# A change to a kernel

A Trainium2 kernel in Tile for eight cores. Each change is traced through the code before it is run; then its result is given, and at the end why.

## The inputs

From the reference program:

~~~python
D_MODEL = 1024
BATCH = 1
SEQ = 1024
DEPTH = 2
N_A = max(1, DEPTH // 2)
N_B = DEPTH - N_A
D_CONV = D_MODEL
CONV_K = 3
N_HEADS = 16
HEAD_DIM = D_MODEL // N_HEADS
D_ATTN = N_HEADS * HEAD_DIM
Q_BLOCK = 128
EPS = 1e-6
kernel_name = "yoco_shortconv_stickbreaking_adaln"
_drawn_inputs = setup_float32
def setup_float32(seed: int = 0) -> dict:
    key = jax.random.key(0)
    ks = jax.random.split(key, 20)
    D = D_MODEL
    nrm = lambda k, shape, s: jax.random.normal(k, shape, jnp.float32) * s
    return {
        "x": nrm(ks[0], (BATCH, SEQ, D), 1.0),
        "c": nrm(ks[1], (BATCH, D), 1.0),
        "a_mod_w": nrm(ks[2], (N_A, D, 3 * D), 0.02),
        "a_mod_b": nrm(ks[3], (N_A, 3 * D), 0.01),
        "a_norm_g": 1.0 + nrm(ks[4], (N_A, D), 0.02),
        "a_w_in": nrm(ks[5], (N_A, D, 4 * D_CONV), D ** -0.5),
        "a_conv_w": nrm(ks[6], (N_A, CONV_K, D_CONV), CONV_K ** -0.5),
        "a_w_out": nrm(ks[7], (N_A, D_CONV, D), D_CONV ** -0.5),
        "kv_mod_w": nrm(ks[8], (D, 2 * D), 0.02),
        "kv_mod_b": nrm(ks[9], (2 * D,), 0.01),
        "kv_norm_g": 1.0 + nrm(ks[10], (D,), 0.02),
        "w_kv": nrm(ks[11], (D, 2 * D_ATTN), D ** -0.5),
        "b_mod_w": nrm(ks[12], (N_B, D, 3 * D), 0.02),
        "b_mod_b": nrm(ks[13], (N_B, 3 * D), 0.01),
        "b_norm_g": 1.0 + nrm(ks[14], (N_B, D), 0.02),
        "b_w_qz": nrm(ks[15], (N_B, D, 2 * D_ATTN), D ** -0.5),
        "b_w_out": nrm(ks[16], (N_B, D_ATTN, D), D_ATTN ** -0.5),
        "final_norm_g": 1.0 + nrm(ks[17], (D,), 0.02),
    }
def setup_float32(seed=0):
    import zlib
    import numpy as np
    out = dict(_drawn_inputs(seed))
    spreads = {}
    factors = {'a_mod_b': 3.91,
     'a_norm_g': 3.72,
     'kv_mod_b': 8.0,
     'kv_norm_g': 8.0,
     'b_mod_b': 8.0,
     'b_norm_g': 8.0,
     'final_norm_g': 2.885}
    for name, (base, spread) in spreads.items():
        noise = np.random.default_rng([zlib.crc32(name.encode()), seed]).standard_normal(out[name].shape)
        drawn = base * np.exp(spread * noise) if base else spread * noise
        out[name] = __import__('jax').numpy.asarray(drawn.astype(out[name].dtype))
    for name, factor in factors.items():
        out[name] = (out[name] * factor).astype(out[name].dtype)
    return out
def setup_inputs():
    return {k: jnp.asarray(v).astype(jnp.bfloat16) for k, v in setup_float32(0).items()}
~~~

## The kernel

This version passes the check below.

~~~python
from concourse import mybir, bass
AF = mybir.ActivationFunctionType
OP = mybir.AluOpType
AX = mybir.AxisListType
bf = mybir.dt.bfloat16
f16 = mybir.dt.float16
f32 = mybir.dt.float32
RG = [list(range(8))]
EPS = 1e-6
def input_shard_spec():
    ax = ("core_a", "core_b", "hbm")
    return {
        "a_mod_w": (None, None, ax),
        "a_mod_b": (None, ax),
        "kv_mod_w": (None, ax),
        "kv_mod_b": (ax,),
        "b_mod_w": (None, None, ax),
        "b_mod_b": (None, ax),
    }
def kernel(tc, ins, outs):
    nc = tc.nc
    ins = {k: t[tuple(slice(None) for _ in t.shape)] for k, t in ins.items()}
    PS = bass.MemoryType.PSUM
    with (
        tc.tile_pool(name="sb", bufs=1) as sb,
        tc.tile_pool(name="wk", bufs=2) as wk,
        tc.tile_pool(name="pbig", bufs=2, space=PS) as pbig,
        tc.tile_pool(name="pt", bufs=2, space=PS) as pt,
        tc.tile_pool(name="pm", bufs=1, space=PS) as pmm,
        tc.manual_schedule(),
    ):
        x = ins["x"][0]
        out = outs[0][0]
        queue = []
        def bulk(dst, src, depth=3):
            d = nc.sync.dma_start(out=dst, in_=src)
            if len(queue) >= depth:
                tc.add_manual_dep(
                    d.ins, queue[-depth].ins.name,
                    mybir.DependencyInfo(mybir.DependencyClass.Sync, mybir.DependencyReason.DATA),
                    reason="bounds the transfers in flight",
                )
            queue.append(d)
            return d
        def rows8(ap):
            return ap.rearrange("(a b) -> a b", b=128)
        def kxn(ap):
            return ap.rearrange("(a p) c -> p a c", p=128)
        warm0 = sb.tile([1, 1], f32, name="warm0")
        nc.vector.memset(warm0[:], 0.0)
        nc.scalar.activation(warm0[:], warm0[:], AF.Silu)
        vecs = sb.tile([32, 128], bf, name="vecs")
        nc.scalar.dma_start(out=vecs[0:8, :], in_=rows8(ins["c"][0]))
        bmod = sb.tile([1, 1024], bf, name="bmod")
        nc.scalar.dma_start(out=bmod[:, 0:384], in_=ins["a_mod_b"])
        nc.scalar.dma_start(out=vecs[8:16, :], in_=rows8(ins["a_norm_g"][0]))
        wam = sb.tile([128, 8, 384], bf, name="wam", tag="s6")
        amw = kxn(ins["a_mod_w"][0])
        for k0, k1 in ((0, 3), (3, 6), (6, 8)):
            bulk(wam[:, k0:k1], amw[:, k0:k1])
        pid = nc.sync.partition_id()
        hh = (pid >> 2).with_bounds(min_val=0, max_val=1)
        g4 = (pid & 3).with_bounds(min_val=0, max_val=3)
        xtt = sb.tile([128, 4, 1024], bf, name="xtt", tag="s8x")
        xh = sb.tile([4, 1024], bf, name="xh")
        def load_x(s, j):
            bulk(xtt[:, 2 * s + j, :], x[bass.ds(hh * 256 + (512 * s + 128 * j), 128), :])
        wins = [sb.tile([128, 8, 2, 256], bf, name=f"win{i}", tag=("s8a", "s8b")[i]) for i in range(2)]
        winv = ins["a_w_in"][0].rearrange("(a p) (g c) -> p a g c", p=128, g=4)
        def load_win(i, j):
            src = (2, 1, 3, 0)[2 * i + j]
            for k0 in (0, 4):
                bulk(wins[i][:, k0:k0 + 4, j], winv[:, k0:k0 + 4, src, bass.ds(g4 * 256, 256)])
        load_x(0, 0)
        load_x(0, 1)
        load_win(0, 0)
        load_win(0, 1)
        load_x(1, 0)
        load_x(1, 1)
        bulk(xh[0:2, :], x[bass.ds(hh * 254, 2), :])
        bulk(xh[2:4, :], x[bass.ds(hh * 256 + 510, 2), :])
        cwr = sb.tile([3, 256], bf, name="cwr")
        bulk(cwr[:], ins["a_conv_w"][0][:, bass.ds(g4 * 256, 256)])
        load_win(1, 0)
        load_win(1, 1)
        wkm = sb.tile([128, 8, 640], bf, name="wkm")
        kmw = kxn(ins["kv_mod_w"])
        bmw = kxn(ins["b_mod_w"][0])
        for k0 in (0, 4):
            bulk(wkm[:, k0:k0 + 4, 0:256], kmw[:, k0:k0 + 4])
        for k0, k1 in ((0, 3), (3, 6), (6, 8)):
            bulk(wkm[:, k0:k1, 256:640], bmw[:, k0:k1])
        xo = sb.tile([128, 1024], bf, name="xo")
        for s in range(4):
            bulk(xo[32 * s:32 * s + 32, :], x[bass.ds(pid * 32 + 256 * s, 32), :])
        wao = sb.tile([128, 8, 1024], bf, name="wao")
        aow = kxn(ins["a_w_out"][0])
        for o in range(4):
            for k0 in (0, 4):
                bulk(wao[:, k0:k0 + 4, o * 256:(o + 1) * 256], aow[:, k0:k0 + 4, o * 256:(o + 1) * 256])
        wp = sb.tile([128, 8, 4, 128], bf, name="wp")
        wqv = ins["b_w_qz"][0].rearrange("(a p) (g c) -> p a g c", p=128, g=2)
        wkv = ins["w_kv"].rearrange("(a p) (g c) -> p a g c", p=128, g=2)
        for g in (2, 0, 3, 1):
            v = wqv[:, :, g] if g < 2 else wkv[:, :, g - 2]
            bulk(wp[:, :, g], v[:, :, bass.ds(pid * 128, 128)])
        wbo = sb.tile([128, 8, 1024], bf, name="wbo")
        for k in range(8):
            bulk(wbo[:, k], ins["b_w_out"][0][k * 128:(k + 1) * 128, :])
        gfin = sb.tile([128, 256], bf, name="gfin")
        for c in range(4):
            bulk(gfin[c * 32:(c + 1) * 32, :], ins["final_norm_g"][c * 256:(c + 1) * 256].unsqueeze(0).broadcast_to([32, 256]))
        ident = sb.tile([128, 128], bf, name="ident")
        nc.gpsimd.memset(ident[:], 0.0)
        nc.gpsimd.affine_select(
            out=ident[:], in_=ident[:], compare_op=OP.not_equal, fill=1.0, base=0,
            pattern=[[-1, 128]], channel_multiplier=1,
        )
        identh = sb.tile([128, 128], f16, name="identh")
        nc.gpsimd.tensor_copy(identh[:], ident[:])
        mneg = sb.tile([128, 128], bf, name="mneg")
        nc.gpsimd.memset(mneg[:], 0.0)
        nc.gpsimd.affine_select(
            out=mneg[:], in_=mneg[:], compare_op=OP.is_ge, fill=-1e30, base=-1,
            pattern=[[-1, 128]], channel_multiplier=1,
        )
        mhalf = sb.tile([128, 1], f32, name="mhalf")
        nc.gpsimd.memset(mhalf[:], -0.5)
        ones = sb.tile([128, 128], f32, name="ones")
        nc.gpsimd.memset(ones[:], 1.0)
        onesq = sb.tile([128, 128], bf, name="onesq")
        nc.gpsimd.memset(onesq[:], 1.0)
        onesb = sb.tile([128, 2], bf, name="onesb")
        nc.gpsimd.memset(onesb[:, 0:1], 1.0)
        nc.gpsimd.memset(onesb[:, 1:2], 0.0)
        zero1 = sb.tile([128, 1], f32, name="zero1")
        nc.gpsimd.memset(zero1[:], 0.0)
        quad = sb.tile([128, 4, 32], f32, name="quad")
        nc.gpsimd.tensor_tensor(quad[:, 0], ident[:, 0:32], ident[:, 32:64], OP.add)
        nc.gpsimd.tensor_tensor(quad[:, 1], ident[:, 64:96], ident[:, 96:128], OP.add)
        nc.gpsimd.tensor_tensor(quad[:, 0], quad[:, 0], quad[:, 1], OP.add)
        for c in range(1, 4):
            nc.gpsimd.tensor_copy(quad[:, c], quad[:, 0])
        idle = sb.tile([128, 512], bf, name="idle")
        nc.gpsimd.memset(idle[:], 0.0)
        def keep_warm(n):
            ps = pmm.tile([128, 512], f32, name="mm")
            for _ in range(n):
                nc.tensor.matmul(ps[:], ident[:], idle[:], start=True, stop=True)
        flags = sb.tile([128, 8], f32, name="flags")
        nc.gpsimd.memset(flags[:, 0:4], 0.0)
        nc.gpsimd.memset(flags[:, 4:8], 1.0)
        def rstd_of(ssq, n, name):
            ms = wk.tile([n, 1], f32, name=f"ms{name}")
            nc.vector.tensor_scalar(ms[:], ssq, 1.0 / 1024, EPS, op0=OP.mult, op1=OP.add)
            r = wk.tile([n, 1], f32, name=f"r{name}")
            nc.gpsimd.tensor_tensor(r[:], ms[:], mhalf[0:n, :], OP.pow)
            return r
        def hilo(src, shape, name):
            hl = sb.tile([*shape, 2], bf, name=name)
            nc.vector.tensor_copy(hl[..., 0], src)
            nc.vector.tensor_tensor(hl[..., 1], src, hl[..., 0], OP.subtract)
            return hl
        def exchange(dst, src, **kw):
            with tc.collective(replica_groups=RG, shared_outs=[dst], sems=1, **kw) as cc:
                (recv,) = cc.sems
                inc = cc.remote_dma_broadcast_einops(dst, src, remote_sem=recv, rearrange="R p S f -> S p R f")
                cc.wait_inc(recv, inc, acquire=[dst])
        def gather(dst, src, **kw):
            with tc.collective(replica_groups=RG, shared_outs=[dst], sems=1, **kw) as cc:
                (recv,) = cc.sems
                inc = cc.remote_dma_broadcast_einops(dst, src, remote_sem=recv, repeat="R p f -> S p R f")
                cc.wait_inc(recv, inc, acquire=[dst])
        vc = sb.tile([128, 38], f32, name="vc")
        keep_warm(8)
        pv = pt.tile([128, 64], bf, name="t")
        nc.tensor.transpose(pv[:, 0:8], vecs[0:8, :], ident[0:8, 0:8])
        sc = sb.tile([128, 8], f32, name="sc")
        nc.scalar.activation(sc[:], pv[:, 0:8], AF.Silu)
        nc.scalar.dma_start(out=vecs[16:24, :], in_=rows8(ins["kv_norm_g"]))
        nc.scalar.dma_start(out=vecs[24:32, :], in_=rows8(ins["b_norm_g"][0]))
        nc.scalar.dma_start(out=bmod[:, 384:640], in_=ins["kv_mod_b"].unsqueeze(0))
        nc.scalar.dma_start(out=bmod[:, 640:1024], in_=ins["b_mod_b"])
        sc2 = hilo(sc[:], [128, 8], "sc2")
        def modulate(w, nblk, boff, name, **kw):
            ps = pt.tile([128, nblk, 2], f32, name="t")
            for j in range(nblk):
                for k in range(8):
                    nc.tensor.matmul(ps[:, j, :], w[:, k, j * 128:(j + 1) * 128], sc2[:, k, :], start=(k == 0), stop=False)
                nc.tensor.matmul(
                    ps[:, j, :], bmod[0:1, boff + j * 128:boff + (j + 1) * 128], onesb[0:1, :], start=False, stop=True
                )
            m = sb.tile([128, nblk], f32, name=name)
            nc.vector.tensor_reduce(m[:], ps[:], axis=AX.X, op=OP.add)
            every = sb.tile([128, 8, nblk], f32, name=name + "_all")
            gather(every[:], m[:], **kw)
            return every
        moda = modulate(wam, 3, 0, "moda")[:].rearrange("p r j -> p (r j)")
        gsa = sb.tile([128, 8], f32, name="gsa")
        sha = moda[:, 0:8]
        gatea = moda[:, 16:24]
        hT = sb.tile([128, 8, 516], bf, name="hT")
        def normed(rows, n):
            junk = wk.tile([n, 1024], bf, name="junk")
            ssq = wk.tile([n, 1], f32, name="ssqx")
            nc.scalar.activation(junk[:], rows, AF.Square, accum_out=ssq[:])
            r = rstd_of(ssq[:], n, "x")
            xn = wk.tile([n, 1024], bf, name="xn")
            nc.vector.tensor_scalar(xn[:], rows, r[:], None, op0=OP.mult)
            return xn
        def modulated(dst, src, k):
            if k % 2:
                nc.scalar.activation(dst, src, AF.Identity, scale=gsa[:, k:k + 1], bias=sha[:, k:k + 1])
            else:
                nc.vector.tensor_scalar(dst, src, gsa[:, k:k + 1], sha[:, k:k + 1], op0=OP.mult, op1=OP.add)
        def transposed_x(p, xn):
            for k in range(8):
                nc.tensor.transpose(p[:, k], xn[:, k * 128:(k + 1) * 128], ident[:])
        xoT = sb.tile([128, 8, 128], bf, name="xoT")
        cwd = sb.tile([128, 6, 128], bf, name="cwd")
        cu = sb.tile([128, 2, 2, 258], bf, name="cu")
        x1T = [sb.tile([128, 8, 64], f32, name=f"x1T{h}") for h in range(2)]
        yrs = [sb.tile([128, 8, 2, 32], bf, name=f"yr{h}") for h in range(2)]
        x1hl = []
        xall = [sb.tile([128, 8, 8, 64], bf, name=f"xall{h}") for h in range(2)]
        def proj_a(ps, i, js, s):
            for cb in range(2):
                for k in range(8):
                    for j in js:
                        nc.tensor.matmul(
                            ps[:, j, cb * 256:cb * 256 + 256], wins[i][:, k, j, cb * 128:cb * 128 + 128],
                            hT[:, k, 4 + s * 256:260 + s * 256], start=(k == 0), stop=(k == 7),
                        )
        fl = sb.tile([128, 1], f32, name="fl")
        def halo():
            ph = pt.tile([128, 2, 2, 4], f32, name="t")
            for j in range(2):
                for cb in range(2):
                    for k in range(8):
                        nc.tensor.matmul(
                            ph[:, j, cb, :], wins[0][:, k, j, cb * 128:cb * 128 + 128], hT[:, k, 0:4],
                            start=(k == 0), stop=(k == 7),
                        )
            uh = sb.tile([128, 2, 4], f32, name="uh")
            nc.vector.tensor_copy(uh[:], ph[:, 0])
            ch = sb.tile([128, 2, 4], f32, name="ch")
            nc.vector.tensor_tensor(ch[:], ph[:, 1], uh[:], OP.mult)
            nc.vector.tensor_scalar(cu[:, 0, :, 0:2], ch[:, :, 0:2], fl[:], None, op0=OP.mult)
            nc.vector.tensor_copy(cu[:, 1, :, 0:2], ch[:, :, 2:4])
        def layer_a1(s):
            p1 = pbig.tile([128, 2, 512], f32, name="big")
            proj_a(p1, 0, (0, 1), s)
            return p1
        def layer_a2(s, p1):
            u = wk.tile([128, 512], f32, name="u")
            nc.scalar.copy(u[:], p1[:, 0])
            nc.vector.tensor_tensor(
                cu[:, s, :, 2:258], p1[:, 1].rearrange("p (a b) -> p a b", a=2), u[:].rearrange("p (a b) -> p a b", a=2), OP.mult
            )
            if s == 0:
                halo()
            p2 = pbig.tile([128, 2, 512], f32, name="big")
            proj_a(p2, 1, (0,), s)
            sz = wk.tile([128, 512], f32, name="sz")
            nc.scalar.activation(sz[:], p2[:, 0], AF.Silu)
            pc = pmm.tile([128, 512], f32, name=("mm", "po")[s])
            for cb in range(2):
                for j in range(3):
                    nc.tensor.matmul(
                        pc[:, cb * 256:cb * 256 + 256], cwd[:, 2 * j + cb], cu[:, s, cb, j:j + 256], start=(j == 0), stop=(j == 2)
                    )
            csz = wk.tile([128, 512], f32, name="csz")
            nc.vector.tensor_tensor(csz[:], pc[:], sz[:], OP.mult)
            proj_a(p2, 1, (1,), s)
            y = wk.tile([128, 8, 2, 32], bf, name="y", tag="k1")
            nc.vector.tensor_tensor(
                y[:], p2[:, 1].rearrange("p (c S t) -> p S c t", c=2, S=8), csz[:].rearrange("p (c S t) -> p S c t", c=2, S=8), OP.mult
            )
            exchange(yrs[s][:].rearrange("p r c t -> p r (c t)"), y[:].rearrange("p r c t -> p r (c t)"))
        def out_a(px, s, o):
            yr = yrs[s]
            for k in range(8):
                nc.tensor.matmul(
                    px[:, o, :], wao[:, k, o * 128:(o + 1) * 128],
                    yr[:].rearrange("p (a g) c t -> p g c a t", a=2)[:, k // 2, k % 2], start=(k == 0), stop=(k == 7)
                )
        def norm_out_a(px, s):
            x1 = x1T[s]
            nc.vector.tensor_tensor(x1[:], px[:], gatea.unsqueeze(2).broadcast_to([128, 8, 64]), OP.mult)
            nc.vector.tensor_tensor(x1[:], x1[:], xoT[:, :, s * 64:(s + 1) * 64], OP.add)
            sq = wk.tile([128, 8, 64], bf, name="sq", tag="k1")
            nc.scalar.activation(sq[:], x1[:], AF.Square)
            pss = pt.tile([64, 1], f32, name="t")
            for k in range(8):
                nc.tensor.matmul(pss[:], sq[:, k, :], onesb[:, 0:1], start=(k == 0), stop=(k == 7))
            r = rstd_of(pss[:], 64, "1")
            dg = wk.tile([64, 64], f32, name="dg")
            nc.vector.tensor_scalar(dg[:], ident[0:64, 0:64], r[:], None, op0=OP.mult)
            prb = pt.tile([128, 64], f32, name="t")
            nc.tensor.matmul(prb[:], ones[0:64, :], dg[:], start=True, stop=True)
            xn1 = wk.tile([128, 8, 64], bf, name="xn1", tag="k1")
            nc.vector.tensor_tensor(xn1[:], x1[:], prb[:].unsqueeze(1).broadcast_to([128, 8, 64]), OP.mult)
            gather(xall[s][:].rearrange("p r k t -> p r (k t)"), xn1[:].rearrange("p k t -> p (k t)"))
            x1hl.append(hilo(x1[:], [128, 8, 64], f"x1hl{s}"))
        keep_warm(4)
        p0 = pbig.tile([128, 8, 256], bf, name="big")
        xn0 = normed(xtt[:, 0, :], 128)
        xn1 = normed(xtt[:, 1, :], 128)
        transposed_x(p0[:, :, 0:128], xn0)
        pv2 = pt.tile([128, 64], bf, name="t")
        nc.tensor.transpose(pv2[:, 0:16], vecs[0:16, :], ident[0:16, 0:16])
        nc.vector.tensor_copy(vc[:, 8:16], pv2[:, 8:16])
        transposed_x(p0[:, :, 128:256], xn1)
        nc.vector.scalar_tensor_tensor(gsa[:], moda[:, 8:16], 1.0, vc[:, 8:16], OP.add, OP.mult)
        for k in range(8):
            modulated(hT[:, k, 4:260], p0[:, k, :], k)
        p1 = layer_a1(0)
        xn2 = normed(xtt[:, 2, :], 128)
        p2 = pt.tile([128, 8, 128], bf, name="t")
        transposed_x(p2, xn2)
        xn3 = normed(xtt[:, 3, :], 128)
        p3 = pt.tile([128, 8, 128], bf, name="t")
        transposed_x(p3, xn3)
        xnh = normed(xh[:], 4)
        for j, p in ((0, p2), (1, p3)):
            for k in range(8):
                dst, src = hT[:, k, 260 + 128 * j:388 + 128 * j], p[:, k, :]
                if k % 3 == 2:
                    nc.scalar.activation(dst, src, AF.Identity, scale=gsa[:, k:k + 1], bias=sha[:, k:k + 1])
                else:
                    nc.vector.tensor_scalar(dst, src, gsa[:, k:k + 1], sha[:, k:k + 1], op0=OP.mult, op1=OP.add)
        ph = pt.tile([128, 8, 4], bf, name="t")
        for k in range(8):
            nc.tensor.transpose(ph[:, k, :], xnh[:, k * 128:(k + 1) * 128], ident[0:4, 0:4])
        hh1 = sb.tile([128, 8, 4], f32, name="hh1")
        nc.vector.tensor_tensor(hh1[:], ph[:], gsa[:].unsqueeze(2).broadcast_to([128, 8, 4]), OP.mult)
        nc.vector.tensor_tensor(hT[:, :, 0:4], hh1[:], sha.unsqueeze(2).broadcast_to([128, 8, 4]), OP.add)
        vid = nc.vector.partition_id()
        nc.vector.tensor_copy(fl[:], flags[:, bass.ds(vid, 1)])
        pv3 = pt.tile([128, 64], bf, name="t")
        for cb in range(2):
            nc.tensor.transpose(pv3[:, cb * 4:cb * 4 + 3], cwr[:, cb * 128:(cb + 1) * 128], ident[0:3, 0:3])
        nc.vector.tensor_copy(vc[:, 32:38].rearrange("p (j c) -> p c j", c=2), pv3[:, 0:8].rearrange("p (c j) -> p c j", c=2)[:, :, 0:3])
        for j in range(6):
            nc.vector.tensor_scalar(cwd[:, j], ident[:], vc[:, 32 + j:33 + j], None, op0=OP.mult)
        layer_a2(0, p1)
        p1 = layer_a1(1)
        layer_a2(1, p1)
        mod2 = modulate(wkm, 5, 384, "mod2", stream="mod2")
        mkv = sb.tile([128, 16], f32, name="mkv")
        mb = sb.tile([128, 24], f32, name="mb")
        gsk = sb.tile([128, 8], f32, name="gsk")
        gsb = sb.tile([128, 8], f32, name="gsb")
        po = pt.tile([128, 8, 128], bf, name="t")
        for k in range(8):
            nc.tensor.transpose(po[:, k, :], xo[:, k * 128:(k + 1) * 128], ident[:])
        nc.scalar.copy(xoT[:], po[:])
        pv4 = pt.tile([128, 64], bf, name="t")
        nc.tensor.transpose(pv4[:, 0:32], vecs[0:32, :], ident[0:32, 0:32])
        nc.vector.tensor_copy(vc[:, 16:32], pv4[:, 16:32])
        nc.vector.tensor_copy(mkv[:].rearrange("p (r j) -> p r j", j=2), mod2[:, :, 0:2])
        nc.vector.tensor_copy(mb[:].rearrange("p (r j) -> p r j", j=3), mod2[:, :, 2:5])
        nc.vector.scalar_tensor_tensor(gsk[:], mkv[:, 8:16], 1.0, vc[:, 16:24], OP.add, OP.mult)
        nc.vector.scalar_tensor_tensor(gsb[:], mb[:, 8:16], 1.0, vc[:, 24:32], OP.add, OP.mult)
        shk = hilo(mkv[:, 0:8], [128, 8], "shk")
        shb = hilo(mb[:, 0:8], [128, 8], "shb")
        pxa = pmm.tile([128, 8, 64], f32, name="mm")
        pxb = pmm.tile([128, 8, 64], f32, name="po")
        for o in range(8):
            out_a(pxa, 0, o)
            if o % 2:
                out_a(pxb, 1, o - 1)
                out_a(pxb, 1, o)
        norm_out_a(pxa, 0)
        norm_out_a(pxb, 1)
        pg = pbig.tile([128, 8, 128], f32, name="big")
        for k in range(8):
            dgk = wk.tile([128, 128], bf, name="dgk")
            nc.vector.tensor_scalar(dgk[:], ident[:], mb[:, 16 + k:17 + k], None, op0=OP.mult)
            nc.tensor.matmul(pg[:, k, :], onesq[:], dgk[:], start=True, stop=True)
        grow = sb.tile([128, 1024], bf, name="grow")
        nc.scalar.copy(grow[:], pg[:].rearrange("p a b -> p (a b)"))
        pb2 = pt.tile([128, 4, 2], f32, name="t")
        b2 = sb.tile([128, 4], f32, name="b2")
        wpf = sb.tile([128, 4, 8, 128], bf, name="wpf")
        for g in (2, 0, 3, 1):
            gs = gsb if g < 2 else gsk
            for k in range(8):
                nc.vector.tensor_scalar(wpf[:, g, k], wp[:, k, g], gs[:, k:k + 1], None, op0=OP.mult)
            for k in range(8):
                nc.tensor.matmul(pb2[:, g, :], wp[:, k, g, :], (shb if g < 2 else shk)[:, k, :], start=(k == 0), stop=(k == 7))
            nc.vector.tensor_reduce(b2[:, g:g + 1], pb2[:, g, :], axis=AX.X, op=OP.add)
        qkv = sb.tile([128, 2, 1024], bf, name="qkv")
        qT, kT = qkv[:, 0, :], qkv[:, 1, :]
        vT = sb.tile([128, 1025], f16, name="vT")
        nc.gpsimd.memset(vT[:, 0:1], 0.0)
        dvT = sb.tile([128, 1024], f16, name="dvT")
        dv = sb.tile([128, 8, 128], f16, name="dv")
        zs = sb.tile([128, 1024], f32, name="zs")
        def project(ps, h, g):
            cols = slice(h * 512, h * 512 + 512)
            for k in range(8):
                rhs = xall[h][:, :, k, :].rearrange("p r (a t) -> p a r t", a=2)
                nc.tensor.matmul(ps, wpf[:, g, k, :], rhs, start=(k == 0), stop=(k == 7))
            bias = b2[:, g:g + 1]
            if g == 0:
                nc.scalar.activation(qT[:, cols], ps, AF.Identity, bias=bias)
            elif g == 2:
                nc.scalar.activation(kT[:, cols], ps, AF.Identity, bias=bias)
            elif g == 3:
                c0 = h * 512
                nc.scalar.activation(vT[:, c0 + 1:c0 + 513], ps, AF.Identity, bias=bias)
                nc.gpsimd.tensor_tensor(dvT[:, cols], vT[:, c0:c0 + 512], vT[:, c0 + 1:c0 + 513], OP.subtract)
                p = pt.tile([128, 4, 128], f16, name="t")
                for j in range(4):
                    nc.tensor.transpose(p[:, j, :], dvT[:, c0 + j * 128:c0 + (j + 1) * 128], identh[:])
                nc.scalar.copy(dv[:, h * 4:h * 4 + 4, :], p[:])
            else:
                sgz = wk.tile([128, 512], f32, name="sgz", tag="u")
                nc.scalar.activation(sgz[:], ps, AF.Sigmoid, bias=bias)
                nc.vector.scalar_tensor_tensor(zs[:, cols], ps, bias, sgz[:], OP.add, OP.mult)
        Pt = sb.tile([128, 3, 1024], f16, name="Pt", tag="s8x")
        gTs = [sb.tile([128, 8, 32], bf, name=f"gT{h}") for h in range(4)]
        pos = {}
        def weigh(i, e):
            n = 128 * (i + 1)
            rows = slice(e * 64, e * 64 + 64)
            z = pbig.tile([128, 1024], f32, name="big")
            for c0 in range(0, n, 512):
                c1 = min(n, c0 + 512)
                last = c1 == n
                nc.tensor.matmul(z[:, c0:c1], qT[rows, i * 128:(i + 1) * 128], kT[rows, c0:c1], start=True, stop=not last)
                if last:
                    nc.tensor.matmul(z[:, n - 128:n], ident[:], mneg[:], start=False, stop=True)
            s = wk.tile([128, 1024], f32, name="s")
            nc.scalar.activation(s[:, 0:n], z[:, 0:n], AF.Sigmoid, scale=-0.125)
            P = Pt[:, (2 * i + e) % 3, :]
            nc.vector.tensor_tensor_scan(
                P[:, 0:n][:, ::-1], s[:, 0:n][:, ::-1], zero1[:].broadcast_to([128, n]), 1.0, OP.mult, OP.add
            )
            nc.gpsimd.affine_select(
                out=P[:, n - 128:n], in_=P[:, n - 128:n], compare_op=OP.is_ge, fill=0.0, base=-1,
                pattern=[[-1, 128]], channel_multiplier=1,
            )
        def turn(i, e):
            P = Pt[:, (2 * i + e) % 3, :]
            p = pt.tile([128, 8, 128], f16, name="t")
            for j in range(i + 1):
                nc.tensor.transpose(p[:, j, :], P[:, j * 128:(j + 1) * 128], identh[:])
            aT = wk.tile([128, 8, 128], f16, name="aT")
            nc.scalar.copy(aT[:, 0:i + 1, :], p[:, 0:i + 1, :])
            return aT
        def apply(i, e, aT):
            rows = slice(e * 64, e * 64 + 64)
            if e == 0:
                pos[i] = pmm.tile([128, 128], f32, name="po")
                nc.tensor.matmul(pos[i][:], identh[:], vT[:, i * 128:(i + 1) * 128], start=True, stop=False)
            po = pos[i]
            for j in range(i + 1):
                nc.tensor.matmul(po[rows, :], dv[:, j, rows], aT[:, j, :], start=False, stop=(j == i))
            if e == 1:
                S0 = (i % 2) * 4
                nc.vector.tensor_tensor(
                    gTs[i // 2][:, S0:S0 + 4, :], po[:].rearrange("p (S t) -> p S t", t=32),
                    zs[:, i * 128:(i + 1) * 128].rearrange("p (S t) -> p S t", t=32), OP.mult,
                )
        grs = [sb.tile([128, 8, 32], bf, name=f"gr{h}") for h in range(4)]
        def finish(n):
            s, a = n // 2, n % 2
            gr = grs[n]
            ps = pmm.tile([128, 256], f32, name="mm")
            for k in range(8):
                for c in range(4):
                    nc.tensor.matmul(
                        ps[c * 32:c * 32 + 32, :], gr[:, k, :], wbo[:, k, c * 256:c * 256 + 256], start=(k == 0), stop=False,
                        tile_position=(0, c * 32),
                    )
            for j in range(2):
                for q in range(2):
                    for c in range(4):
                        nc.tensor.matmul(
                            ps[c * 32:c * 32 + 32, j * 128:(j + 1) * 128], x1hl[s][:, c * 2 + j, a * 32:a * 32 + 32, q], ident[:],
                            start=False, stop=(j == 1 and q == 1), tile_position=(0, c * 32),
                        )
            junk = wk.tile([128, 256], bf, name="junk2", tag="junk")
            ssq = wk.tile([128, 1], f32, name="ssqf")
            nc.scalar.activation(junk[:], ps[:], AF.Square, accum_out=ssq[:])
            pss = pt.tile([128, 1], f32, name="t")
            nc.tensor.matmul(pss[:], quad[:].rearrange("p a b -> p (a b)"), ssq[:], start=True, stop=True)
            r = rstd_of(pss[:], 128, "f")
            fin = wk.tile([128, 256], bf, name="fin")
            nc.vector.scalar_tensor_tensor(fin[:], ps[:], r[:], gfin[:], OP.mult, OP.mult)
            fall = wk.tile([128, 8, 256], bf, name="fall")
            gather(fall[:], fin[:])
            ov = out.rearrange("(n r t) f -> n t r f", n=4, r=8)
            for c in range(4):
                (nc.sync if c % 2 == 0 else nc.scalar).dma_start(
                    out=ov[n, :, :, c * 256:(c + 1) * 256], in_=fall[c * 32:c * 32 + 32],
                )
        order = (2, 0, 3, 1)
        for i in range(0, 4, 2):
            ps = pbig.tile([128, 2, 512], f32, name="big")
            project(ps[:, 0], 0, order[i])
            project(ps[:, 1], 0, order[i + 1])
        def fold(n):
            k, c = n // 2, n % 2
            nc.gpsimd.tensor_tensor(
                wbo[:, k, c * 512:(c + 1) * 512], wbo[:, k, c * 512:(c + 1) * 512], grow[:, c * 512:(c + 1) * 512], OP.mult
            )
        units = [(i, e) for i in range(8) for e in range(2)]
        for n in range(6):
            fold(n)
        weigh(0, 0)
        weigh(0, 1)
        aTs = {}
        for n in range(18):
            if n < 8 and n % 2 == 0:
                ps = pmm.tile([128, 512], f32, name="mm")
                project(ps[:], 1, order[n // 2])
            if n < 14:
                weigh(*units[n + 2])
            if n < 16:
                aTs[n] = turn(*units[n])
            if 1 <= n < 17:
                apply(*units[n - 1], aTs.pop(n - 1))
                if (n - 1) % 4 == 3:
                    q = (n - 1) // 4
                    exchange(grs[q][:], gTs[q][:])
            if n < 10:
                fold(6 + n)
            if n in (11, 12, 14, 17):
                finish((11, 12, 14, 17).index(n))
~~~

## The check

Each version is built for the chip and then run in the instruction-level simulator with its race detector on. The run must end, and the outputs must be finite and agree with the reference within bounds. A version can fail by a data race, a semaphore race, a deadlock, NaN or inf, wrong values, a read of memory that it has not written, or a refusal by the build. The simulator fills memory that was never written with NaN and refuses most reads of bytes that still belong to an earlier tile. Tile gives a tile its slot at its first write; tiles of one tag take their slots in the order in which the code first writes them, while other ready work may be reordered; a deadlock over slots is found when the kernel is built.

## Change 1, to the kernel above

~~~diff
--- before.py
+++ after.py
@@ -48,11 +48,15 @@
             return ap.rearrange("(a p) c -> p a c", p=128)
         warm0 = sb.tile([1, 1], f32, name="warm0")
         nc.vector.memset(warm0[:], 0.0)
+        idle = sb.tile([128, 512], bf, name="idle")
+        nc.vector.memset(idle[:], 0.0)
+        vid = nc.vector.partition_id()
         nc.scalar.activation(warm0[:], warm0[:], AF.Silu)
-        vecs = sb.tile([32, 128], bf, name="vecs")
+        vecs = sb.tile([16, 128], bf, name="vecs")
+        vecs2 = sb.tile([16, 128], bf, name="vecs2")
         nc.scalar.dma_start(out=vecs[0:8, :], in_=rows8(ins["c"][0]))
-        bmod = sb.tile([1, 1024], bf, name="bmod")
-        nc.scalar.dma_start(out=bmod[:, 0:384], in_=ins["a_mod_b"])
+        bmoda = sb.tile([1, 384], bf, name="bmoda")
+        nc.scalar.dma_start(out=bmoda[:], in_=ins["a_mod_b"])
         nc.scalar.dma_start(out=vecs[8:16, :], in_=rows8(ins["a_norm_g"][0]))
         wam = sb.tile([128, 8, 384], bf, name="wam", tag="s6")
         amw = kxn(ins["a_mod_w"][0])
@@ -77,22 +81,27 @@
         load_win(0, 1)
         load_x(1, 0)
         load_x(1, 1)
-        bulk(xh[0:2, :], x[bass.ds(hh * 254, 2), :])
-        bulk(xh[2:4, :], x[bass.ds(hh * 256 + 510, 2), :])
+        nc.sync.dma_start(out=xh[0:2, :], in_=x[bass.ds(hh * 254, 2), :])
+        nc.sync.dma_start(out=xh[2:4, :], in_=x[bass.ds(hh * 256 + 510, 2), :])
         cwr = sb.tile([3, 256], bf, name="cwr")
-        bulk(cwr[:], ins["a_conv_w"][0][:, bass.ds(g4 * 256, 256)])
+        nc.sync.dma_start(out=cwr[:], in_=ins["a_conv_w"][0][:, bass.ds(g4 * 256, 256)])
         load_win(1, 0)
         load_win(1, 1)
         wkm = sb.tile([128, 8, 640], bf, name="wkm")
         kmw = kxn(ins["kv_mod_w"])
         bmw = kxn(ins["b_mod_w"][0])
+        nc.sync.dma_start(out=vecs2[0:8, :], in_=rows8(ins["kv_norm_g"]))
+        nc.sync.dma_start(out=vecs2[8:16, :], in_=rows8(ins["b_norm_g"][0]))
+        bmodb = sb.tile([1, 640], bf, name="bmodb")
+        nc.sync.dma_start(out=bmodb[:, 0:256], in_=ins["kv_mod_b"].unsqueeze(0))
+        nc.sync.dma_start(out=bmodb[:, 256:640], in_=ins["b_mod_b"])
         for k0 in (0, 4):
             bulk(wkm[:, k0:k0 + 4, 0:256], kmw[:, k0:k0 + 4])
         for k0, k1 in ((0, 3), (3, 6), (6, 8)):
             bulk(wkm[:, k0:k1, 256:640], bmw[:, k0:k1])
         xo = sb.tile([128, 1024], bf, name="xo")
         for s in range(4):
-            bulk(xo[32 * s:32 * s + 32, :], x[bass.ds(pid * 32 + 256 * s, 32), :])
+            nc.sync.dma_start(out=xo[32 * s:32 * s + 32, :], in_=x[bass.ds(pid * 32 + 256 * s, 32), :])
         wao = sb.tile([128, 8, 1024], bf, name="wao")
         aow = kxn(ins["a_w_out"][0])
         for o in range(4):
@@ -109,7 +118,10 @@
             bulk(wbo[:, k], ins["b_w_out"][0][k * 128:(k + 1) * 128, :])
         gfin = sb.tile([128, 256], bf, name="gfin")
         for c in range(4):
-            bulk(gfin[c * 32:(c + 1) * 32, :], ins["final_norm_g"][c * 256:(c + 1) * 256].unsqueeze(0).broadcast_to([32, 256]))
+            nc.sync.dma_start(
+                out=gfin[c * 32:(c + 1) * 32, :],
+                in_=ins["final_norm_g"][c * 256:(c + 1) * 256].unsqueeze(0).broadcast_to([32, 256]),
+            )
         ident = sb.tile([128, 128], bf, name="ident")
         nc.gpsimd.memset(ident[:], 0.0)
         nc.gpsimd.affine_select(
@@ -141,8 +153,6 @@
         nc.gpsimd.tensor_tensor(quad[:, 0], quad[:, 0], quad[:, 1], OP.add)
         for c in range(1, 4):
             nc.gpsimd.tensor_copy(quad[:, c], quad[:, 0])
-        idle = sb.tile([128, 512], bf, name="idle")
-        nc.gpsimd.memset(idle[:], 0.0)
         def keep_warm(n):
             ps = pmm.tile([128, 512], f32, name="mm")
             for _ in range(n):
@@ -161,6 +171,10 @@
             nc.vector.tensor_copy(hl[..., 0], src)
             nc.vector.tensor_tensor(hl[..., 1], src, hl[..., 0], OP.subtract)
             return hl
+        def interleave(*gens):
+            gens = list(gens)
+            while gens:
+                gens = [g for g in gens if next(g, g) is not g]
         def exchange(dst, src, **kw):
             with tc.collective(replica_groups=RG, shared_outs=[dst], sems=1, **kw) as cc:
                 (recv,) = cc.sems
@@ -172,30 +186,29 @@
                 inc = cc.remote_dma_broadcast_einops(dst, src, remote_sem=recv, repeat="R p f -> S p R f")
                 cc.wait_inc(recv, inc, acquire=[dst])
         vc = sb.tile([128, 38], f32, name="vc")
-        keep_warm(8)
+        fl = sb.tile([128, 1], f32, name="fl")
+        nc.vector.tensor_copy(fl[:], flags[:, bass.ds(vid, 1)])
+        keep_warm(5)
         pv = pt.tile([128, 64], bf, name="t")
         nc.tensor.transpose(pv[:, 0:8], vecs[0:8, :], ident[0:8, 0:8])
         sc = sb.tile([128, 8], f32, name="sc")
         nc.scalar.activation(sc[:], pv[:, 0:8], AF.Silu)
-        nc.scalar.dma_start(out=vecs[16:24, :], in_=rows8(ins["kv_norm_g"]))
-        nc.scalar.dma_start(out=vecs[24:32, :], in_=rows8(ins["b_norm_g"][0]))
-        nc.scalar.dma_start(out=bmod[:, 384:640], in_=ins["kv_mod_b"].unsqueeze(0))
-        nc.scalar.dma_start(out=bmod[:, 640:1024], in_=ins["b_mod_b"])
         sc2 = hilo(sc[:], [128, 8], "sc2")
-        def modulate(w, nblk, boff, name, **kw):
+        keep_warm(4)
+        def modulate(w, nblk, bias, name, **kw):
             ps = pt.tile([128, nblk, 2], f32, name="t")
             for j in range(nblk):
                 for k in range(8):
                     nc.tensor.matmul(ps[:, j, :], w[:, k, j * 128:(j + 1) * 128], sc2[:, k, :], start=(k == 0), stop=False)
                 nc.tensor.matmul(
-                    ps[:, j, :], bmod[0:1, boff + j * 128:boff + (j + 1) * 128], onesb[0:1, :], start=False, stop=True
+                    ps[:, j, :], bias[0:1, j * 128:(j + 1) * 128], onesb[0:1, :], start=False, stop=True
                 )
             m = sb.tile([128, nblk], f32, name=name)
             nc.vector.tensor_reduce(m[:], ps[:], axis=AX.X, op=OP.add)
             every = sb.tile([128, 8, nblk], f32, name=name + "_all")
             gather(every[:], m[:], **kw)
             return every
-        moda = modulate(wam, 3, 0, "moda")[:].rearrange("p r j -> p (r j)")
+        moda = modulate(wam, 3, bmoda, "moda")[:].rearrange("p r j -> p (r j)")
         gsa = sb.tile([128, 8], f32, name="gsa")
         sha = moda[:, 0:8]
         gatea = moda[:, 16:24]
@@ -209,7 +222,7 @@
             nc.vector.tensor_scalar(xn[:], rows, r[:], None, op0=OP.mult)
             return xn
         def modulated(dst, src, k):
-            if k % 2:
+            if k < 4:
                 nc.scalar.activation(dst, src, AF.Identity, scale=gsa[:, k:k + 1], bias=sha[:, k:k + 1])
             else:
                 nc.vector.tensor_scalar(dst, src, gsa[:, k:k + 1], sha[:, k:k + 1], op0=OP.mult, op1=OP.add)
@@ -231,7 +244,6 @@
                             ps[:, j, cb * 256:cb * 256 + 256], wins[i][:, k, j, cb * 128:cb * 128 + 128],
                             hT[:, k, 4 + s * 256:260 + s * 256], start=(k == 0), stop=(k == 7),
                         )
-        fl = sb.tile([128, 1], f32, name="fl")
         def halo():
             ph = pt.tile([128, 2, 2, 4], f32, name="t")
             for j in range(2):
@@ -290,17 +302,21 @@
             nc.vector.tensor_tensor(x1[:], x1[:], xoT[:, :, s * 64:(s + 1) * 64], OP.add)
             sq = wk.tile([128, 8, 64], bf, name="sq", tag="k1")
             nc.scalar.activation(sq[:], x1[:], AF.Square)
+            yield
             pss = pt.tile([64, 1], f32, name="t")
             for k in range(8):
                 nc.tensor.matmul(pss[:], sq[:, k, :], onesb[:, 0:1], start=(k == 0), stop=(k == 7))
             r = rstd_of(pss[:], 64, "1")
+            yield
             dg = wk.tile([64, 64], f32, name="dg")
             nc.vector.tensor_scalar(dg[:], ident[0:64, 0:64], r[:], None, op0=OP.mult)
+            yield
             prb = pt.tile([128, 64], f32, name="t")
             nc.tensor.matmul(prb[:], ones[0:64, :], dg[:], start=True, stop=True)
             xn1 = wk.tile([128, 8, 64], bf, name="xn1", tag="k1")
             nc.vector.tensor_tensor(xn1[:], x1[:], prb[:].unsqueeze(1).broadcast_to([128, 8, 64]), OP.mult)
             gather(xall[s][:].rearrange("p r k t -> p r (k t)"), xn1[:].rearrange("p k t -> p (k t)"))
+            yield
             x1hl.append(hilo(x1[:], [128, 8, 64], f"x1hl{s}"))
         keep_warm(4)
         p0 = pbig.tile([128, 8, 256], bf, name="big")
@@ -325,7 +341,7 @@
         for j, p in ((0, p2), (1, p3)):
             for k in range(8):
                 dst, src = hT[:, k, 260 + 128 * j:388 + 128 * j], p[:, k, :]
-                if k % 3 == 2:
+                if j == 0:
                     nc.scalar.activation(dst, src, AF.Identity, scale=gsa[:, k:k + 1], bias=sha[:, k:k + 1])
                 else:
                     nc.vector.tensor_scalar(dst, src, gsa[:, k:k + 1], sha[:, k:k + 1], op0=OP.mult, op1=OP.add)
@@ -335,8 +351,6 @@
         hh1 = sb.tile([128, 8, 4], f32, name="hh1")
         nc.vector.tensor_tensor(hh1[:], ph[:], gsa[:].unsqueeze(2).broadcast_to([128, 8, 4]), OP.mult)
         nc.vector.tensor_tensor(hT[:, :, 0:4], hh1[:], sha.unsqueeze(2).broadcast_to([128, 8, 4]), OP.add)
-        vid = nc.vector.partition_id()
-        nc.vector.tensor_copy(fl[:], flags[:, bass.ds(vid, 1)])
         pv3 = pt.tile([128, 64], bf, name="t")
         for cb in range(2):
             nc.tensor.transpose(pv3[:, cb * 4:cb * 4 + 3], cwr[:, cb * 128:(cb + 1) * 128], ident[0:3, 0:3])
@@ -346,7 +360,8 @@
         layer_a2(0, p1)
         p1 = layer_a1(1)
         layer_a2(1, p1)
-        mod2 = modulate(wkm, 5, 384, "mod2", stream="mod2")
+        nc.scalar.activation(warm0[:], warm0[:], AF.Sigmoid)
+        mod2 = modulate(wkm, 5, bmodb, "mod2", stream="mod2")
         mkv = sb.tile([128, 16], f32, name="mkv")
         mb = sb.tile([128, 24], f32, name="mb")
         gsk = sb.tile([128, 8], f32, name="gsk")
@@ -356,14 +371,21 @@
             nc.tensor.transpose(po[:, k, :], xo[:, k * 128:(k + 1) * 128], ident[:])
         nc.scalar.copy(xoT[:], po[:])
         pv4 = pt.tile([128, 64], bf, name="t")
-        nc.tensor.transpose(pv4[:, 0:32], vecs[0:32, :], ident[0:32, 0:32])
-        nc.vector.tensor_copy(vc[:, 16:32], pv4[:, 16:32])
+        nc.tensor.transpose(pv4[:, 0:16], vecs2[:], ident[0:16, 0:16])
+        nc.vector.tensor_copy(vc[:, 16:32], pv4[:, 0:16])
         nc.vector.tensor_copy(mkv[:].rearrange("p (r j) -> p r j", j=2), mod2[:, :, 0:2])
         nc.vector.tensor_copy(mb[:].rearrange("p (r j) -> p r j", j=3), mod2[:, :, 2:5])
         nc.vector.scalar_tensor_tensor(gsk[:], mkv[:, 8:16], 1.0, vc[:, 16:24], OP.add, OP.mult)
         nc.vector.scalar_tensor_tensor(gsb[:], mb[:, 8:16], 1.0, vc[:, 24:32], OP.add, OP.mult)
         shk = hilo(mkv[:, 0:8], [128, 8], "shk")
         shb = hilo(mb[:, 0:8], [128, 8], "shb")
+        pg = pbig.tile([128, 8, 128], f32, name="big")
+        for k in range(8):
+            dgk = wk.tile([128, 128], bf, name="dgk")
+            nc.vector.tensor_scalar(dgk[:], ident[:], mb[:, 16 + k:17 + k], None, op0=OP.mult)
+            nc.tensor.matmul(pg[:, k, :], onesq[:], dgk[:], start=True, stop=True)
+        grow = sb.tile([128, 1024], bf, name="grow")
+        nc.scalar.copy(grow[:], pg[:].rearrange("p a b -> p (a b)"))
         pxa = pmm.tile([128, 8, 64], f32, name="mm")
         pxb = pmm.tile([128, 8, 64], f32, name="po")
         for o in range(8):
@@ -371,15 +393,7 @@
             if o % 2:
                 out_a(pxb, 1, o - 1)
                 out_a(pxb, 1, o)
-        norm_out_a(pxa, 0)
-        norm_out_a(pxb, 1)
-        pg = pbig.tile([128, 8, 128], f32, name="big")
-        for k in range(8):
-            dgk = wk.tile([128, 128], bf, name="dgk")
-            nc.vector.tensor_scalar(dgk[:], ident[:], mb[:, 16 + k:17 + k], None, op0=OP.mult)
-            nc.tensor.matmul(pg[:, k, :], onesq[:], dgk[:], start=True, stop=True)
-        grow = sb.tile([128, 1024], bf, name="grow")
-        nc.scalar.copy(grow[:], pg[:].rearrange("p a b -> p (a b)"))
+        interleave(norm_out_a(pxa, 0), norm_out_a(pxb, 1))
         pb2 = pt.tile([128, 4, 2], f32, name="t")
         b2 = sb.tile([128, 4], f32, name="b2")
         wpf = sb.tile([128, 4, 8, 128], bf, name="wpf")
@@ -485,16 +499,18 @@
             junk = wk.tile([128, 256], bf, name="junk2", tag="junk")
             ssq = wk.tile([128, 1], f32, name="ssqf")
             nc.scalar.activation(junk[:], ps[:], AF.Square, accum_out=ssq[:])
+            yield
             pss = pt.tile([128, 1], f32, name="t")
             nc.tensor.matmul(pss[:], quad[:].rearrange("p a b -> p (a b)"), ssq[:], start=True, stop=True)
             r = rstd_of(pss[:], 128, "f")
+            yield
             fin = wk.tile([128, 256], bf, name="fin")
             nc.vector.scalar_tensor_tensor(fin[:], ps[:], r[:], gfin[:], OP.mult, OP.mult)
             fall = wk.tile([128, 8, 256], bf, name="fall")
             gather(fall[:], fin[:])
             ov = out.rearrange("(n r t) f -> n t r f", n=4, r=8)
             for c in range(4):
-                (nc.sync if c % 2 == 0 else nc.scalar).dma_start(
+                nc.sync.dma_start(
                     out=ov[n, :, :, c * 256:(c + 1) * 256], in_=fall[c * 32:c * 32 + 32],
                 )
         order = (2, 0, 3, 1)
@@ -513,6 +529,7 @@
         weigh(0, 0)
         weigh(0, 1)
         aTs = {}
+        live = []
         for n in range(18):
             if n < 8 and n % 2 == 0:
                 ps = pmm.tile([128, 512], f32, name="mm")
@@ -528,5 +545,7 @@
                     exchange(grs[q][:], gTs[q][:])
             if n < 10:
                 fold(6 + n)
-            if n in (11, 12, 14, 17):
-                finish((11, 12, 14, 17).index(n))
+            if n in (11, 13, 15):
+                live.append(finish((11, 13, 15).index(n)))
+            live = [g for g in live if next(g, g) is not g]
+        interleave(*live, finish(3))
~~~

### Trace

**1. The hunks in order.**
- `idle` moves to the top and is cleared by the vector engine. `vid` moves to the top.
- `vecs` becomes 16 rows and `vecs2` (16 rows) is new. `bmod` splits into `bmoda` (384) and `bmodb` (640).
- Halo, `cwr`, `xo` and `gfin` loads leave `bulk` for plain `nc.sync.dma_start`. The `vecs2` and `bmodb` loads join that queue.
- `interleave` is new. `fl` is filled early. `keep_warm(8)` becomes 5 plus 4.
- `modulate` takes a bias tile. `modulated` and the p2/p3 loop divide work differently between the scalar and vector engines.
- `norm_out_a` and `finish` become generators, the first with four yields, the second with two.
- A `Sigmoid` warm-up is added on `warm0`. `pv4` reads `vecs2`. `pg`/`grow` moves before `pxa`.
- Output stores all go on sync. `finish` starts at n = 11, 13, 15, with the last after the loop.

**2. Early writes.** Does `keep_warm` read an `idle` that is written? `nc.vector.memset(idle[:], 0.0)` covers [128, 512], and `ident` still comes from gpsimd before the first call. `fl` reads `flags[:, bass.ds(vid, 1)]`; both memsets, columns 0:4 and 4:8, stand above that copy in the code, so the index 0..7 is always covered. `fl` is declared there and `halo` uses the same name later. Each has a writer before its reader.

**3. Vectors and biases.** `vecs[0:8]` holds c and `vecs[8:16]` a_norm_g. `pv` reads rows 0:8 and `pv2` rows 0:16, both loaded. `vecs2[0:8]` is kv_norm_g and `vecs2[8:16]` b_norm_g; `pv4[:, 0:16]` is a 16-row transpose against `ident[0:16, 0:16]`, and the copy writes `vc[:, 16:32]`. So `gsk` gets kv at 16:24 and `gsb` gets b at 24:32, as before.

For `modulate(wkm, 5, bmodb, ...)`, j = 0 reads 0:128, j = 1 128:256 (kv), and j = 4 512:640 (the end of b). The old offset 384 pointed at the same values. For `bmoda`, j = 2 reads 256:384, the end of the tile. Both operands are SBUF bf16 with one partition.

**4. Unbounded transfers.** Does leaving `bulk` lose an order that data relied on? `bulk` adds only a dependency between a transfer and the one three earlier, with the reason "bounds the transfers in flight". The destinations `xh`, `cwr`, `xo`, `gfin`, `vecs2` and `bmodb` are each fresh tiles with disjoint slices, and their readers are tracked through the tile. None of these tiles shares a tag, so no earlier owner's bytes are involved. The dropped limit concerns pacing only.

**5. Space.** `bmod` was 2048 bytes per partition; 768 + 1280 is the same. `vecs2` adds 256. Large `sb` tiles come to 161618 bytes and the large `wk` tags to 22528 × 2 = 45056, together 206674. About thirty small `sb` tiles and sixteen small `wk` slots, at 32 bytes or a little more each, add roughly 1.8 KB, near 208500. The addition gives under 208800 against about 208 KiB. Even with every small tile counted at 128 bytes the sum is 212562 + 256 = 212818, which still fits.

**6. Engine split over PSUM.** `p0` is [128, 8, 256] bf16, 4 KiB, two banks, so k = 0..3 is bank 0 and k = 4..7 bank 1. `if k < 4` therefore gives each bank to one engine. For p2 and p3, `j == 0` gives p2 to the scalar engine and p3, another tile, to the vector engine. The Trainium skill's PSUM page says two engines on one bank and quadrant at once collide; this division keeps them apart. Every `hT` column is still written once: 0:4, 4:260, 260:388, 388:516.

**7. `pg` moved.** It needs `mb`, which is filled from `mod2` a few lines above, plus `onesq` and `ident`. Its `pbig` slot follows `p1`/`p2` of `layer_a2(1)`, whose readers precede it in code. Could the tensor queue now lock up? The `pg` matmuls wait for `dgk`, hence for the mod2 gather, and the out_a matmuls stand behind them. Every core issues its mod2 matmuls and gather before `pg`, and that gather needs nothing from out_a. The chain has no return edge.

**8. `norm_out_a` interleaved.** In `next(g, g) is not g`, a yield gives None, so the generator stays; an end returns g, so it leaves. Trip 1: x1, sq for s = 0, then s = 1. Trip 2: pss0, ms0, r0, then pss1, ms1, r1. Trip 3: dg0, dg1. Trip 4: prb0, xn1_0, gather 0, then prb1, xn1_1, gather 1. Trip 5: the hilo of 0, then of 1, so `x1hl[0]` and `x1hl[1]` are in the right order.

Tag k1, two slots: y0, y1, sq0, sq1, xn1_0, xn1_1. xn1_0 replaces sq0, last read by the pss0 matmuls, which are already issued; xn1_1 replaces sq1, read by pss1. Tag t, two slots: pss0, pss1, prb0, prb1. prb0 waits for ms0, which stands ahead of dg0 on the vector queue. `ms1`, `r1` and `dg` each have two live tiles in two slots. All release edges point backwards. Gathers run in one order on all cores.

**9. `finish` schedule.** n = 11: finish(0) part 1. n = 12: part 2. n = 13: `live` is [finish(0), finish(1)]; the first completes part 3, then the second runs part 1. n = 14: finish(1) part 2. n = 15: finish(1) part 3, then finish(2) part 1. n = 16: part 2. n = 17: finish(2) part 3, and it leaves the list. Then finish(3) runs in three trips.

Tag mm has one slot. Does ps1 get written before ps0's last read, `fin`? At n = 13 the older generator comes first in the list, so `fin` of 0 precedes the matmuls of 1; the same holds at 15 and after 17. The projections' last mm tile is at n = 6. No cycle on that slot.

**10. Data for `finish`.** Exchanges of q = 0..3 are at n = 4, 8, 12, 16. finish(0) at 11, finish(1) at 13, finish(2) at 15 and finish(3) after 17 each follow theirs. Folds end at n = 9 with fold(15), before the first read of `wbo`. pss takes a `pt` slot after the `turn` tile, whose copy is already issued, and is read at once by `rstd_of`. `ssqf`, `msf` and `rf` have two slots and at most two owners.

**11. Stores on sync.** `fall` has two slots; finish(2) reuses that of finish(0), whose four stores are tracked readers, and `shared_outs=[dst]` names the tile to the collective. The ready signalling inside `tc.collective` is not printed. Output rows and columns are the same expressions. All bulk loads precede these stores on the queue and depend on none of them.

**12. Sigmoid on `warm0`.** In place, [1, 1], sigmoid of silu(0): finite, and read by nothing else.

**13. Weighing.** No fault was found. The riskiest access is `ps` in the single mm slot across yields, closed by the list order in `live = [g for g in live if next(g, g) is not g]`. What remains is the unprinted collective internals. The forecast is a pass.

Verdict before the run: it passes the check (chance of passing: 88 in 100).

### Result

The version passed the check.

## Why change 1 passed

A near version deadlocked:

~~~text
concourse.bass_interp.DeadlockException: Deadlock detected!
Tile mm_1468 (needed by I-1469, InstMatmult from kernel.py::488) is waiting for a slot of tag 'mm' (without tag= or offset=, a tile's tag is its name) of pool 'pm' (bufs=1); all of that tag's slots are held by mm_1381.
If the tiles on a line above must be live at the same time, raise bufs= for their tag or give some of them another tag.
Core 0, ins I-1470, InstMatmult from kernel.py::488 deadlocked waiting for instruction I-1469, InstMatmult from kernel.py::488 to start in instruction I-1470
[cut]
~~~

From that version to this one:

~~~diff
--- before.py
+++ after.py
@@ -546,6 +546,6 @@
             if n < 10:
                 fold(6 + n)
-            if n in (11, 12, 15):
-                live.append(finish((11, 12, 15).index(n)))
+            if n in (11, 13, 15):
+                live.append(finish((11, 13, 15).index(n)))
             live = [g for g in live if next(g, g) is not g]
         interleave(*live, finish(3))
~~~

The easiest place to break is tag `mm`: pool `pm` has `bufs=1`, and each `finish` writes `ps` there before its first yield and reads it last in `fin`, after its second. The next `finish` is therefore safe on this slot if it starts in the trip where the older one runs its third part first, or in a later one.

`if n in (11, 13, 15):` gives that. At 13, finish(0) issues `fin`, then finish(1) writes its `ps`; at 15 the same holds for 1 and 2. finish(2) ends at 17, before `interleave(*live, finish(3))`. `live` keeps the older generator first.

The near version used `(11, 12, 15)`. At 12, finish(0) runs only up to `r`, and finish(1) writes `ps` while the old tile still awaits `fin` at 13. The message says so: `mm_1468` waits for a slot held by `mm_1381`. The message, as far as it is printed, does not name the rest of the cycle; likely, the `weigh` matmuls of trip 13 stand behind the blocked matmuls on the tensor queue, the scan needs them, and `fin` stands behind that scan on the vector queue.

The rule, one slot per `bufs` and no reuse before the last reader, comes from the message and the code.

On a chip. No chip run of this version is shown, and a pass in the simulator leaves that open.

The trace in hindsight. The forecast was right, and step 9 decided it: it walked the `mm` slot through trips 11 to 17 and found `fin` of the older generator ahead of the next matmuls.

Step 13 is false in "closed by the list order": the near version has the same `live` line and deadlocked. The start trips two apart, together with that order, close it.

Step 5 is false in "About thirty small `sb` tiles": 24 are printed, from `warm0` to `b2`. Its 161618 leaves out `vecs2`, which it adds later; 45056 and 206674 recount right. Its 212562 carries the same miscount, 46 tiles and slots at 128 bytes; with 24 and sixteen the sum is 211794, and the conclusion of fit stands.

Step 11 rested on the unprinted inside of `tc.collective`. The result settles the space doubt and, for the simulator only, the collective one.

To carry over. When a helper becomes a generator that holds a tile of a `bufs=1` tag across yields, list for each trip which part of each live generator runs, and check that the old tile's last read is issued before the next generator's first write.
